# A change to a kernel

A Trainium2 kernel in Tile for eight cores. Each change is traced through the code before it is run; then its result is given, and at the end why.

## The inputs

From the reference program:

~~~python
D_MODEL = 2048
BATCH = 1
SEQ = 256
DEPTH = 1
N_META = 16
ATTN_HEADS = 8
ATTN_HEAD_DIM = 128
D_ATTN = ATTN_HEADS * ATTN_HEAD_DIM
D_SSM = D_MODEL // 2
SSM_GROUP = 16
SSM_GROUPS = D_SSM // SSM_GROUP
SSM_STATE = 64
D_FF = 5632
CONV_WIDTH = 3
Q_BLOCK = 128
EPS = 1e-6
IN_SPLITS = [D_ATTN, D_ATTN, D_ATTN, ATTN_HEADS, D_SSM, D_MODEL, D_MODEL]
N_IN = sum(IN_SPLITS)
IN_OFFSETS = [int(o) for o in np.cumsum(IN_SPLITS)[:-1]]
kernel_name = "hybrid_s5_forgetting_attn_convffn"
_drawn_inputs = setup_float32
def setup_float32(seed: int = 0) -> dict:
    key = jax.random.key(0)
    ks = jax.random.split(key, 24)
    nrm = lambda k, s, sc: jax.random.normal(k, s, jnp.float32) * sc
    Dp = DEPTH
    n_idx = jnp.arange(SSM_STATE, dtype=jnp.float32)
    return {
        "x": nrm(ks[0], (BATCH, SEQ, D_MODEL), 1.0),
        "meta": nrm(ks[1], (N_META, D_MODEL), 1.0),
        "g_mix": 1.0 + nrm(ks[2], (Dp, D_MODEL), 0.01),
        "w_in": nrm(ks[3], (Dp, D_MODEL, N_IN), D_MODEL ** -0.5),
        "b_f": jax.random.uniform(ks[4], (Dp, ATTN_HEADS), jnp.float32, 1.0, 6.0),
        "lam_re": -0.5 + nrm(ks[5], (Dp, SSM_GROUPS, SSM_STATE), 0.01),
        "lam_im": math.pi * n_idx + nrm(ks[6], (Dp, SSM_GROUPS, SSM_STATE), 0.01),
        "log_dt": jax.random.uniform(ks[7], (Dp, SSM_GROUPS), jnp.float32, math.log(1e-3), math.log(1e-1)),
        "b_re": nrm(ks[8], (Dp, SSM_GROUPS, SSM_STATE, SSM_GROUP), (2 * SSM_GROUP) ** -0.5),
        "b_im": nrm(ks[9], (Dp, SSM_GROUPS, SSM_STATE, SSM_GROUP), (2 * SSM_GROUP) ** -0.5),
        "c_re": nrm(ks[10], (Dp, SSM_GROUPS, SSM_GROUP, SSM_STATE), (2 * SSM_STATE) ** -0.5),
        "c_im": nrm(ks[11], (Dp, SSM_GROUPS, SSM_GROUP, SSM_STATE), (2 * SSM_STATE) ** -0.5),
        "d_skip": nrm(ks[12], (Dp, D_SSM), 1.0),
        "w_glu": nrm(ks[13], (Dp, D_SSM, 2 * D_MODEL), D_SSM ** -0.5),
        "w_attn_o": nrm(ks[14], (Dp, D_ATTN, D_MODEL), D_ATTN ** -0.5),
        "w_out": nrm(ks[15], (Dp, D_MODEL, D_MODEL), D_MODEL ** -0.5),
        "g_ffn": 1.0 + nrm(ks[16], (Dp, D_MODEL), 0.01),
        "w_up": nrm(ks[17], (Dp, D_MODEL, 2 * D_FF), D_MODEL ** -0.5),
        "conv_w": nrm(ks[18], (Dp, CONV_WIDTH, D_FF), CONV_WIDTH ** -0.5),
        "conv_b": nrm(ks[19], (Dp, D_FF), 0.01),
        "w_down": nrm(ks[20], (Dp, D_FF, D_MODEL), D_FF ** -0.5),
        "g_final": 1.0 + nrm(ks[21], (D_MODEL,), 0.01),
    }
def setup_float32(seed=0):
    import zlib
    import numpy as np
    out = dict(_drawn_inputs(seed))
    spreads = {}
    factors = {'g_mix': 8.0,
     'lam_re': 64.0,
     'lam_im': 38.68,
     'log_dt': 38.832,
     'b_re': 54.008,
     'b_im': 53.864,
     'c_re': 54.44,
     'c_im': 54.864,
     'g_ffn': 32.797,
     'conv_b': 45.794,
     'g_final': 30.56}
    for name, (base, spread) in spreads.items():
        noise = np.random.default_rng([zlib.crc32(name.encode()), seed]).standard_normal(out[name].shape)
        drawn = base * np.exp(spread * noise) if base else spread * noise
        out[name] = __import__('jax').numpy.asarray(drawn.astype(out[name].dtype))
    for name, factor in factors.items():
        out[name] = (out[name] * factor).astype(out[name].dtype)
    return out
def setup_inputs():
    return {k: jnp.asarray(v).astype(jnp.bfloat16) for k, v in setup_float32(0).items()}
~~~

## The kernel

This version passes the check below. Parts that the changes do not touch are left out, as marked.

~~~python
import math
from concourse import mybir
import concourse.bass as bass
BF = mybir.dt.bfloat16
F32 = mybir.dt.float32
AF = mybir.ActivationFunctionType
OP = mybir.AluOpType
AX = mybir.AxisListType
GR = [list(range(8))]
ALL = ("core_a", "core_b", "hbm")
L = 272
T0 = 14
NT = 258
NU = 256
D = 2048
EPS = 1e-6
MAGIC = 12582912.0
TWO_PI = 2.0 * math.pi
# ... lines 19 to 40 left out
def kernel(tc, ins, outs):
    nc = tc.nc
    V, S, G, T, SY = nc.vector, nc.scalar, nc.gpsimd, nc.tensor, nc.sync
# ... lines 44 to 47 left out
    w_up = ins["w_up"][0]
# ... lines 49 to 51 left out
    with (
        tc.manual_schedule(),
        tc.sbuf_pool(name="wts", bufs=1) as wp,
        tc.sbuf_pool(name="cst", bufs=1) as cp,
        tc.sbuf_pool(name="act", bufs=1) as ap,
        tc.sbuf_pool(name="tmp", bufs=2) as tp,
        tc.psum_pool(name="pacc", bufs=7) as pa,
        tc.psum_pool(name="pss", bufs=1) as pss,
    ):
        def psum(name, dt=F32, shape=None):
            return pa.tile(shape or [128, 512], dt, name=name, tag="pa")
        table = S.preload_act_table_set
        act = S.activation
        Yr = ap.tile([128, 8, NT], BF, name="Yr")
        Or = ap.tile([128, 8, NT], BF, name="Or")
        Mr = [ap.tile([128, 8, 260], BF, name=f"Mr{j}") for j in range(2)]
        Hr = [ap.tile([128, 8, 260], BF, name=f"Hr{j}") for j in range(2)]
        SSr = [ap.tile([8, 130], F32, name=f"SSr{j}") for j in range(2)]
        xT = ap.tile([128, 16, L], BF, name="xT")
        Ar = [Yr[:, :, 0:NU], Or[:, :, 0:NU], Mr[0][:, :, 0:NU], Mr[1][:, :, 0:NU]]
        Ar += [xT[:, 0:8, 0:NU], xT[0:64, 8:16, 0:NU]]
        recvs = [Yr, Or, *Mr, *Hr, *SSr, xT]
        with tc.collective(replica_groups=GR, shared_outs=[r[:] for r in recvs], sems=16) as cc:
            sems = iter(cc.sems)
            def bcast(dst, src, pat="R p f -> S p R f"):
                sem = next(sems)
                inc = cc.remote_dma_broadcast_einops(dst, src, remote_sem=sem, repeat=pat)
                cc.wait_inc(sem, inc, acquire=[dst])
            X = [ap.tile([128, D], BF, name=f"X{b}") for b in range(2)]
            SY.dma_start(out=X[0][:], in_=x[0:128, :])
            SY.dma_start(out=X[1][:], in_=x[128:256, :])
            ldt = cp.tile([8, 1], BF, name="ldt")
            S.dma_start(out=ldt[:], in_=ins["log_dt"][0].rearrange("(g o) -> g o", o=1))
            lam = cp.tile([8, 2, 64], BF, name="lam")
            S.dma_start(out=lam[:, 0, :], in_=ins["lam_re"][0])
            S.dma_start(out=lam[:, 1, :], in_=ins["lam_im"][0])
            rows = cp.tile([16, 128], BF, name="rows")
            S.dma_start(out=rows[:], in_=ins["g_mix"][0].rearrange("(k p) -> k p", p=128))
            Xm = Mr[0][0:16].rearrange("p r f -> p (r f)")[:, 0:D]
            S.dma_start(out=Xm, in_=ins["meta"][:, :])
            xm8 = cp.tile([128, 256], BF, name="xm8")
            S.dma_start(out=xm8[:], in_=ins["meta"][:, :].rearrange("t (c f) -> (t c) f", f=256))
            table("natural_log_exp_and_others")
            pid = SY.partition_id()
            def wslice(w, off, n):
                return w[:, bass.ds(pid * n + off, n)].rearrange("(k p) n -> p k n", p=128)
            Wuk = wp.tile([128, 16, 256], BF, name="Wuk", tag="t1")
            Wu, Wk = Wuk[:, :, 0:128], Wuk[:, :, 128:256]
            SY.dma_start(out=Wu, in_=wslice(w_in, 3080, 128))
            SY.dma_start(out=Wk, in_=wslice(w_in, 1024, 128))
            Wqv = wp.tile([128, 16, 257], BF, name="Wqv", tag="t2")
            Wq, Wv = Wqv[:, :, 0:128], Wqv[:, :, 128:257]
            SY.dma_start(out=Wq, in_=wslice(w_in, 0, 128))
            SY.dma_start(out=Wv[:, :, 0:128], in_=wslice(w_in, 2048, 128))
            SY.dma_start(out=Wv[:, :, 128:129], in_=wslice(w_in, 3072, 1))
            bfc = cp.tile([128, 1], BF, name="bfc")
            bff = cp.tile([128, 1], F32, name="bff")
            SY.dma_start(out=bfc[:], in_=ins["b_f"][0:1, 0:1].to_broadcast([128, 1]))
            Wa = wp.tile([128, 16, 256], BF, name="Wa", tag="wa")
            SY.dma_start(out=Wa[:], in_=wslice(w_in, 4104, 256))
            Wb = wp.tile([128, 16, 256], BF, name="Wb", tag="wb")
            SY.dma_start(out=Wb[:], in_=wslice(w_in, 6152, 256))
            Wo = wp.tile([128, 8, 256], BF, name="Wo")
            SY.dma_start(out=Wo[:], in_=ins["w_attn_o"][0].rearrange("(k p) n -> p k n", p=128))
            onesf = cp.tile([128, 128], F32, name="onesf")
            V.memset(onesf[:], 1.0)
            onesL = cp.tile([128, L], BF, name="onesL")
# ... lines 119 to 121 left out
            G.affine_select(out=idf[:], in_=onesf[:], compare_op=OP.is_equal, fill=0.0, base=0, pattern=[[-1, 128]], channel_multiplier=1)
# ... lines 123 to 125 left out
            G.dma_start(out=brow[:, 0], in_=ins["b_re"][0].rearrange("g p c -> p g c"))
            G.dma_start(out=brow[:, 1], in_=ins["b_im"][0].rearrange("g p c -> p g c"))
            crow = cp.tile([128, 2, 64], BF, name="crow")
            G.dma_start(out=crow[:, 0], in_=ins["c_re"][0].rearrange("g c p -> (g c) p"))
            G.dma_start(out=crow[:, 1], in_=ins["c_im"][0].rearrange("g c p -> (g c) p"))
            ti = cp.tile([128, L], F32, name="ti")
            G.iota(ti[:], pattern=[[1, L]], base=0, channel_multiplier=0, allow_small_or_imprecise_dtypes=True)
            gmask = cp.tile([128, 8], BF, name="gmask")
            gm1 = cp.tile([128, 8], BF, name="gm1")
            G.affine_select(out=gm1[:], in_=onesL[:, 0:8], compare_op=OP.is_ge, fill=0.0, base=0, pattern=[[-16, 8]], channel_multiplier=1)
            G.affine_select(out=gmask[:], in_=gm1[:], compare_op=OP.is_ge, fill=0.0, base=15, pattern=[[16, 8]], channel_multiplier=-1)
            msel = cp.tile([128, 16], F32, name="msel")
            ms1 = cp.tile([128, 16], F32, name="ms1")
            G.affine_select(out=ms1[:], in_=onesf[:, 0:16], compare_op=OP.is_ge, fill=0.0, base=0, pattern=[[-8, 16]], channel_multiplier=1)
            G.affine_select(out=msel[:], in_=ms1[:], compare_op=OP.is_ge, fill=0.0, base=7, pattern=[[8, 16]], channel_multiplier=-1)
            epsc = cp.tile([128, 1], F32, name="epsc")
            V.memset(epsc[:], EPS)
            hpi = cp.tile([128, 1], F32, name="hpi")
            V.memset(hpi[:], math.pi / 2)
# ... lines 145 to 148 left out
            ss = cp.tile([128, 3], F32, name="ss")
            V.memset(ss[:], 1.0)
            fz = cp.tile([128, 3], F32, name="fz")
            V.memset(fz[:], 0.0)
            Utri = cp.tile([128, L], BF, name="Utri")
            G.affine_select(out=Utri[:], in_=onesL[:], compare_op=OP.is_ge, fill=0.0, base=0, pattern=[[1, L]], channel_multiplier=-1)
            cmask = cp.tile([128, 128], BF, name="cmask")
            G.affine_select(out=cmask[:], in_=zer[:], compare_op=OP.is_ge, fill=NEG, base=0, pattern=[[-1, 128]], channel_multiplier=1)
            W1 = ap.tile([128, 8 * 144], BF, name="W1", tag="W1")
            W2 = ap.tile([128, 8 * 144], BF, name="W2", tag="W2")
            G.memset(W1[:], 0.0)
            G.memset(W2[:], 0.0)
            gm = cp.tile([128, 16], F32, name="gm")
            pt = psum("pt", BF, [128, 16])
            T.transpose(pt[:], rows[:], idb[0:16, 0:16])
            V.tensor_copy(gm[:], pt[:])
            SY.dma_start(out=rows2[2:3, :], in_=ins["d_skip"][:, :])
            SY.dma_start(out=rows2[0:2, :], in_=ins["g_ffn"][0].rearrange("(k p) -> k p", p=128))
            cwf = ins["conv_w"][0].rearrange("j (a p) -> (j a) p", p=64)
            cbf = ins["conv_b"][0].rearrange("(a p) -> a p", p=64)
            SY.dma_start(out=rows2[3:36, 0:64], in_=cwf)
            SY.dma_start(out=rows2[3:35, 64:128], in_=cwf[1:33])
            SY.dma_start(out=rows2[36:47, 0:64], in_=cbf)
# ... lines 172 to 177 stand in the diff
            sc = cp.tile([8, 12, 64], F32, name="sc")
            lr, li = lam[:, 0, :], lam[:, 1, :]
            V.tensor_scalar(sc[:, 0], lr, dt[:], None, op0=OP.mult)
            V.tensor_scalar(sc[:, 1], li, dt[:], 1.0 / TWO_PI, op0=OP.mult, op1=OP.mult)
            V.tensor_scalar(sc[:, 2], sc[:, 1], MAGIC, MAGIC, op0=OP.add, op1=OP.subtract)
            th = prow[:, 0, 0]
            V.tensor_tensor(th, sc[:, 1], sc[:, 2], op=OP.subtract)
            mag = prow[:, 1, 0]
            act(mag, sc[:, 0], AF.Exp)
            V.tensor_copy(prow[:, 0, 1], th)
# ... lines 188 to 211 stand in the diff
            def x_tr(kk):
                px = psum("px", BF, [128, 2, L])
                for k in range(2):
                    for b, (o, n) in enumerate(TB):
                        T.transpose(px[:, k, o:o + n], XB[b][:, 128 * (2 * kk + k):128 * (2 * kk + k) + 128], idb[0:n, 0:n])
                PX.append(px)
            def x_hi(k):
                S.activation(xT[:, k, :], PX[k // 2][:, k % 2], AF.Copy, scale=gm[:, k:k + 1])
            def x_lo(k):
                V.scalar_tensor_tensor(xL[:, k, :], PX[k // 2][:, k % 2], gm[:, k:k + 1], xT[:, k, :], op0=OP.mult, op1=OP.subtract)
            rsl = cp.tile([128, 3], F32, name="rsl")
            rsc = cp.tile([128, 3], F32, name="rsc")
            R = cp.tile([128, L], F32, name="R")
            S12 = [ap.tile([128, 1032], BF, name=f"S{j}", tag=f"s{j}") for j in range(2)]
# ... lines 226 to 231 stand in the diff
                    PT = cp.tile([128, 4, 8], F32, name="PT")
                    pP = psum("pP", F32, [128, 4, 8])
                    for j in range(2):
                        T.transpose(pP[:, j, :], prow[:, j].rearrange("g a p -> g (a p)"), idf[0:8, 0:8])
# ... lines 236 to 241 stand in the diff
                        T.transpose(pB[:, j], brow[:, j].rearrange("p g c -> p (g c)"), idb[0:64, 0:64])
                    BT = cp.tile([128, 2, 2, 64], BF, name="BT")
                    V.tensor_copy(BT[:, 0], pB[:])
                    V.tensor_copy(BT[:, 1, 0], pB[:, 1])
                    V.tensor_scalar(BT[:, 1, 1], pB[:, 0], -1.0, None, op0=OP.mult)
                    expand(0)
                if kk == 3:
# ... lines 249 to 271 stand in the diff
                    dg = tp.tile([128, 128], F32, name="dg", tag="dg", bufs=3)
                    V.tensor_scalar(dg[0:n, 0:n], idf[0:n, 0:n], rsc[0:n, b:b + 1], None, op0=OP.mult)
                    T.matmul(pR[:, o:o + n], lhsT=onesf[0:n, :], rhs=dg[0:n, 0:n], start=True, stop=True)
                V.tensor_copy(R[:], pR[:, 0:L])
            stream = []
            def fill(n):
                while n > 0 and stream:
                    n -= stream.pop(0)()
            def proj(w, c0, n, t0, nt, done, fine=False):
                box = []
                def step(src, k, start, stop):
                    def go():
                        if start:
                            box.append(psum("ps"))
                        T.matmul(box[0][0:n, 0:nt], lhsT=w[:, k, c0:c0 + n], rhs=src[:, k, t0:t0 + nt], start=start, stop=stop)
                        if stop:
                            done(box[0])
                        return 1
                    return go
                a = [step(xT, k, k == 0, k == 15 and not fine) for k in range(16)]
                b = [step(xL, k, False, k == 15) for k in range(16)] if fine else []
                return a, b
            uT = ap.tile([128, L], BF, name="uT")
            PU = []
            stream += proj(Wu, 0, 128, 0, L, PU.append)[0]
            kT = ap.tile([128, 2, L], BF, name="kT")
            qT = ap.tile([128, 2, NT], BF, name="qT")
            def k_done(ps):
                kf = tp.tile([128, L], F32, name="kf", tag="tf", bufs=6)
                V.tensor_tensor(kf[:], ps[:, 0:L], R[:], op=OP.mult)
                S.activation(kT[:, 0], kf[:], AF.Copy)
                V.tensor_tensor(kT[:, 1], kf[:], kT[:, 0], op=OP.subtract)
            def q_done(ps):
                qf = tp.tile([128, NT], F32, name="qf", tag="tf", bufs=6)
                V.scalar_tensor_tensor(qf[:], ps[:, 0:NT], 128.0 ** -0.5, R[:, T0:L], op0=OP.mult, op1=OP.mult)
                S.activation(qT[:, 0], qf[:], AF.Copy)
# ... lines 308 to 325 stand in the diff
                def step(k):
                    def go():
                        if k == 0 and b == 0:
                            V.tensor_copy(bff[:], bfc[:])
                        if k == 0:
                            box.append(psum("pv"))
                        pv = box[0]
                        T.matmul(pv[0:n, 0:129], lhsT=xT[:, k, o:o + n], rhs=Wv[:, k, :], start=(k == 0), stop=(k == 15))
                        if k == 15:
                            S.activation(Vt[0:n, b], pv[0:n, 0:128], AF.Copy, scale=rsc[0:n, b:b + 1])
                            V.tensor_scalar(fz[0:n, b:b + 1], pv[0:n, 128:129], rsc[0:n, b:b + 1], bff[0:n], op0=OP.mult, op1=OP.add)
                        return 0.5
                    return go
# ... lines 339 to 352 stand in the diff
                p1 = psum("p1")
                p2 = psum("p2")
                T.matmul(p2[:, 0:L], lhsT=S12[1][:, g], rhs=uT[:], start=True, stop=True)
                T.matmul(p1[:, 0:L], lhsT=S12[0][:, g], rhs=uT[:], start=True, stop=True)
                p2s = tp.tile([128, L], BF, name="p2s", tag="tb", bufs=8)
                S.activation(p2s[:], p2[:, 0:L], AF.Copy)
                ra = tp.tile([128, L], F32, name="ra", tag="tf", bufs=6)
                rb = tp.tile([128, L], F32, name="rb", tag="tf", bufs=6)
                V.tensor_tensor(ra[:], p1[:, 0:L], COS[:, g], op=OP.mult)
                G.tensor_tensor(rb[:], p2s[:], SIN[:, g], op=OP.mult)
# ... lines 363 to 372 stand in the diff
                return gc
# ... lines 374 to 416 stand in the diff
                pP2 = psum("pP2", F32, [128, 2, 8])
                for j in range(2):
                    T.transpose(pP2[:, j, :], prow[:, 2 + j].rearrange("g a p -> g (a p)"), idf[0:8, 0:8])
                V.tensor_copy(PT[:, 2:4], pP2[:])
                pC = psum("pC", BF, [128, 2, 128])
# ... lines 422 to 435 stand in the diff
                V.scalar_tensor_tensor(lf[:, 0], fz[:], -1.0, fz[:], op0=OP.mult, op1=OP.min)
                act(lf[:, 1], lf[:, 0], AF.Exp)
                act(lf[:, 1], lf[:, 1], AF.Ln, bias=onesf[:, 0:1])
                V.tensor_scalar(lf[:, 2], fz[:], -1.0, 0.0, op0=OP.mult, op1=OP.max)
                V.tensor_tensor(lf[:, 3], lf[:, 1], lf[:, 2], op=OP.add)
                V.tensor_copy(hl[:, 0], lf[:, 3])
                V.tensor_tensor(hl[:, 1], lf[:, 3], hl[:, 0], op=OP.subtract)
            blocks = [(14, 2, 16), (16, 128, 144), (144, 128, 272)]
            order = (2, 1, 0)
            oT = ap.tile([128, NT], BF, name="oT")
            PSC, MX, PP = {}, {}, {}
            def scores():
                for qi in order:
                    q0, nq, nk = blocks[qi]
                    qs = q0 - T0
                    psc = PSC[qi] = psum("psc")
                    for a_, b_ in ((0, 0), (1, 0), (0, 1)):
                        T.matmul(psc[0:nq, 0:nk], lhsT=qT[:, a_, qs:qs + nq], rhs=kT[:, b_, 0:nk], start=(a_ + b_ == 0), stop=False)
                    T.matmul(psc[0:nq, nk - nq:nk], lhsT=idb[0:nq, 0:nq], rhs=cmask[0:nq, 0:nq], start=False, stop=False)
            def softmax_in():
                for qi in order:
# ... lines 457 to 459 left out
                    for b, o, n in kb:
                        for j in range(2):
                            T.matmul(psc[0:nq, o:nk], lhsT=hl[0:n, j, b:b + 1].to_broadcast([n, nq]), rhs=Utri[0:n, 0:nk - o], start=False, stop=(b == kb[-1][0] and j == 1))
                for qi in order:
                    q0, nq, nk = blocks[qi]
                    psc = PSC[qi]
                    mx = MX[qi] = tp.tile([128, 4], F32, name="mx", tag="mx", bufs=3)
                    V.reduce_max(mx[0:nq, 0:1], psc[0:nq, 0:nk], axis=AX.X)
                    V.tensor_scalar(mx[0:nq, 1:2], mx[0:nq, 0:1], -1.0, None, op0=OP.mult)
                    P = PP[qi] = tp.tile([128, L], BF, name="P", tag="tb", bufs=8)
                    act(P[0:nq, 0:nk], psc[0:nq, 0:nk], AF.Exp, bias=mx[0:nq, 1:2], accum_out=mx[0:nq, 2:3])
            def softmax_out(order):
                for qi in order:
                    q0, nq, nk = blocks[qi]
                    qs = q0 - T0
                    mx, P = MX[qi], PP[qi]
                    kb = [(b, o, n) for b, (o, n) in enumerate(TB) if o < nk]
                    V.reciprocal(mx[0:nq, 3:4], mx[0:nq, 2:3])
                    V.tensor_scalar(P[0:nq, 0:nk], P[0:nq, 0:nk], mx[0:nq, 3:4], None, op0=OP.mult)
                    pT = psum("pT", BF, [128, 3, 128])
                    PTs = tp.tile([128, 3, 128], BF, name="PTs", tag="PTs")
                    fill(10)
                    for b, o, n in kb:
                        T.transpose(pT[0:n, b, 0:nq], P[0:nq, o:o + n], idb[0:nq, 0:nq])
                    for b, o, n in kb:
                        S.activation(PTs[0:n, b, 0:nq], pT[0:n, b, 0:nq], AF.Copy)
                    fill(5)
                    po = psum("po")
                    for b, o, n in kb:
                        T.matmul(po[:, 0:nq], lhsT=Vt[0:n, b], rhs=PTs[0:n, b, 0:nq], start=(b == 0), stop=(b == kb[-1][0]))
                    iot = S.activation(oT[:, qs:qs + nq], po[:, 0:nq], AF.Copy)
                return iot
            GC = {}
            for g in range(8):
# ... lines 494 to 519 stand in the diff
            T.transpose(pt2[:], rows2[:], idb[0:64, 0:64])
            V.tensor_copy(dsk[:], pt2[:, 2:3])
            pc = cp.tile([128, 64], F32, name="pc")
            V.tensor_copy(pc[:], pt2[:])
            gffn, cw0, cb0 = 0, 3, 36
            yf = tp.tile([128, NT], F32, name="yf", tag="tf", bufs=6)
            V.scalar_tensor_tensor(yf[:], uT[:, T0:L], dsk[:], py[:, 0:NT], op0=OP.mult, op1=OP.add)
            yT = ap.tile([128, NT], BF, name="yT")
            table("gelu_apprx_tanh_and_others")
            igelu = act(yT[:], yf[:], AF.Gelu_apprx_tanh)
            bcast(Yr[:], yT[:])
            iot = softmax_out((1, 0))
            bcast(Or[:], oT[:])
# ... lines 533 to 539 stand in the diff
            xo = ap.tile([128, 2, 256], BF, name="xo")
            xo2 = ap.tile([2, 256], BF, name="xo2")
            SY.dma_start(out=xo[:], in_=x[:, bass.ds(pid * 256, 256)].rearrange("(b p) c -> p b c", p=128))
# ... lines 543 to 556 stand in the diff
            mT = [ap.tile([128, 2, n], BF, name=f"mT{h}") for h, (o, n) in enumerate(HALF)]
            def gemm(dst, w, c0, src, o, n):
                for j in range(2):
                    for k in range(8):
                        T.matmul(dst[:, j], lhsT=w[:, k, c0 + 128 * j:c0 + 128 * j + 128], rhs=src[:, k, o:o + n], start=(k == 0), stop=(k == 7))
            for h, (o, n) in enumerate(HALF):
                pyb = psum("pyb")[:, 0:2 * n].rearrange("p (j t) -> p j t", j=2)
                gemm(pyb, Wy, 256, Yr, o, n)
                syb = tp.tile([128, 2, n], BF, name="syb", tag="tb", bufs=8)
                act(syb[:], pyb, AF.Sigmoid)
                V.tensor_tensor(syb[:], syb[:], sga[:, :, o:o + n], op=OP.mult)
                pya = psum("pya")[:, 0:2 * n].rearrange("p (j t) -> p j t", j=2)
                gemm(pya, Wy, 0, Yr, o, n)
                t1 = tp.tile([128, 2, n], F32, name="t1", tag="tf", bufs=6)
                V.tensor_tensor(t1[:], pya, syb[:], op=OP.mult)
                pat = psum("pat")[:, 0:2 * n].rearrange("p (j t) -> p j t", j=2)
                gemm(pat, Wo, 0, Or, o, n)
                t2 = tp.tile([128, 2, n], F32, name="t2", tag="tf", bufs=6)
                V.tensor_tensor(t2[:], pat, sgb[:, :, o:o + n], op=OP.mult)
                V.tensor_tensor(mT[h][:], t1[:], t2[:], op=OP.add)
                bcast(Mr[h][:, :, 0:2 * n], mT[h][:].rearrange("p j t -> p (j t)"))
            xoT = ap.tile([128, 2, NT], BF, name="xoT")
            for j in range(2):
                pxo = psum("pxo", BF, [128, NT])
                T.transpose(pxo[:, 0:2], xo2[:, 128 * j:128 * j + 128], idb[0:2, 0:2])
                for b in range(2):
                    T.transpose(pxo[:, 2 + 128 * b:130 + 128 * b], xo[:, b, 128 * j:128 * j + 128], idb[:])
                V.tensor_copy(xoT[:, j], pxo[:])
            hT = ap.tile([128, 2, NT], F32, name="hT", tag="s0")
            hg = [ap.tile([128, 2, n], BF, name=f"hg{h}") for h, (o, n) in enumerate(HALF)]
            R2 = ap.tile([128, NT], F32, name="R2", tag="W1")
            table("natural_log_exp_and_others")
            sqs = []
            def hs_of(h, o, n):
                hs = tp.tile([128, 2, n], BF, name="hs", tag="tb", bufs=8)
                S.activation(hs[:], hT[:, :, o:o + n], AF.Square)
                return hs
            for h, (o, n) in enumerate(HALF):
                ph = psum("ph")[:, 0:2 * n].rearrange("p (j t) -> p j t", j=2)
                for j in range(2):
                    for r in range(8):
                        for jj in range(2):
                            T.matmul(ph[:, j], lhsT=Wt[:, 2 * r + jj, 128 * j:128 * j + 128], rhs=Mr[h][:, r, jj * n:jj * n + n], start=(jj == 0 and r == 0), stop=(jj == 1 and r == 7))
                V.tensor_tensor(hT[:, :, o:o + n], ph, xoT[:, :, o:o + n], op=OP.add)
                for j in range(2):
                    ihg = V.tensor_scalar(hg[h][:, j], hT[:, j, o:o + n], pc[:, gffn + j:gffn + j + 1], None, op0=OP.mult)
                bcast(Hr[h][:, :, 0:2 * n], hg[h][:].rearrange("p j t -> p (j t)"))
                sqs.append(hs_of(h, o, n))
            for h, (o, n) in enumerate(HALF):
                hs = sqs[h]
                psq = psum("psq")
                for j in range(2):
                    T.matmul(psq[:, 0:n], lhsT=ones, rhs=hs[:, j], start=(j == 0), stop=(j == 1))
                ssrow = tp.tile([1, 130], F32, name="ssrow", tag="tf", bufs=6)
                V.tensor_copy(ssrow[:, 0:n], psq[0:1, 0:n])
                bcast(SSr[h][:, 0:n], ssrow[:, 0:n], "R p f -> S (R p) f")
            hK = ap.tile([128, 2, 256], F32, name="hK", tag="s1")
            for b in range(2):
                phk = psum("phk")
                for j in range(2):
                    T.transpose(phk[:, 128 * j:128 * j + 128], hT[:, j, 2 + 128 * b:130 + 128 * b], idf[:])
                V.tensor_copy(hK[:, b], phk[:, 0:256])
            after(load_up(8)[0], ihg)
            Wmix = wp.tile([128, 16, 128], BF, name="Wmix")
            wdv = ins["w_down"][0].rearrange("(r f) n -> f r n", r=8)
            Wd = []
            for i, tag in enumerate(("t2", "wa", "wb")):
                t = wp.tile([128, 16, 257 if tag == "t2" else 256], BF, name=f"Wd{i}", tag=tag)
                for j in range(2):
                    Wd.append(t[0:128 if 2 * i + j < 5 else 64, 8 * j:8 * j + 8, 0:256])
            def load_down(i, gate):
                after(SY.dma_start(out=Wd[i], in_=wdv[128 * i:128 * i + Wd[i].shape[0]]), gate)
            def r2_chain():
                pR2 = psum("pR2")
                for h, (o, n) in enumerate(HALF):
                    T.matmul(pR2[:, o:o + n], lhsT=onesf[0:8, :], rhs=SSr[h][:, 0:n], start=True, stop=True)
                R2l = tp.tile([128, NT], F32, name="R2l", tag="tf", bufs=6)
                act(R2l[:], pR2[:, 0:NT], AF.Ln, scale=1.0 / D, bias=epsc[:])
                act(R2[:], R2l[:], AF.Exp, scale=-0.5)
                table("silu_and_others")
            def up(dst, lhs, h, u):
# ... lines 638 to 640 left out
                for jj in range(2):
                    for r in range(8):
                        T.matmul(dst[:, o:o + n - skip], lhsT=lhs(2 * r + jj), rhs=Hr[h][:, r, jj * n + skip:jj * n + n], start=(jj == 0 and r == 0), stop=(jj == 1 and r == 7))
            def wcol(i, u):
                if i == 5:
                    return lambda k: Wmix[:, k]
                t, c = (Wup[0], 128 * i) if i < 2 else (Wup[1], 128 * i - 256)
                return lambda k: t[:, k, u, c:c + 128]
            groups = [(0, 1), (2,), (3,), (4,), (5,)]
            for grp in groups:
                pgs = {}
                if grp == (4,):
                    for u in range(2):
                        G.tensor_copy(Wmix[:, :, 64 * u:64 * u + 64], Wup[1][:, :, u, 384:448])
                for h in range(2):
                    if h == 1 and grp == groups[0]:
                        r2_chain()
                    for i in grp:
                        for u in range(2 if i < 5 else 1):
                            if h == 0:
                                pgs[i, u] = psum(f"pu{u}")
                            up(pgs[i, u], wcol(i, u), h, u)
                for i in grp:
                    n = 128 if i < 5 else 64
                    gT = tp.tile([128, NT], BF, name="gT", tag="tb", bufs=8)
                    V.tensor_tensor(gT[:], pgs[i, 0][:, 0:NT], R2[:], op=OP.mult)
                    uu = tp.tile([128, NU], BF, name="uu", tag="tb", bufs=8)
                    c1 = tp.tile([128, NU], F32, name="c1", tag="tf", bufs=6)
                    cw = lambda j: pc[0:n, cw0 + 11 * j + 2 * i:cw0 + 11 * j + 2 * i + 1]
                    V.tensor_scalar(c1[0:n], gT[0:n, 2:NT], cw(2), pc[0:n, cb0 + 2 * i:cb0 + 2 * i + 1], op0=OP.mult, op1=OP.add)
                    V.scalar_tensor_tensor(c1[0:n], gT[0:n, 1:NT - 1], cw(1), c1[0:n], op0=OP.mult, op1=OP.add)
                    V.scalar_tensor_tensor(c1[0:n], gT[0:n, 0:NU], cw(0), c1[0:n], op0=OP.mult, op1=OP.add)
                    sl = tp.tile([128, NU], BF, name="sl", tag="tb", bufs=8)
                    act(sl[0:n], c1[0:n], AF.Silu)
                    if i < 5:
                        V.tensor_tensor(uu[:], pgs[i, 1][:, 0:NU], R2[:, 2:NT], op=OP.mult)
                    else:
                        S.activation(uu[0:64], gT[64:128, 2:NT], AF.Copy)
# ... lines 679 to 708 left out
~~~

## The check

Each version is built for the chip and then run in the instruction-level simulator with its race detector on. The run must end, and the outputs must be finite and agree with the reference within bounds. A version can fail by a data race, a semaphore race, a deadlock, NaN or inf, wrong values, a read of memory that it has not written, or a refusal by the build. The simulator fills memory that was never written with NaN and refuses most reads of bytes that still belong to an earlier tile. Tile gives a tile its slot at its first write; tiles of one tag take their slots in the order in which the code first writes them, while other ready work may be reordered; a deadlock over slots is found when the kernel is built. The race detector takes semaphore waits and drains, with what follows from them, as order. Queue order serves between TensorE's matmuls and transposes, except in the row-tile case below; on another engine it does not order a compute instruction's write after an earlier compute instruction's read, whatever the distance. It also counts as data races, when nothing orders them, two engines on one PSUM bank and 32-partition quadrant, reads included; two matmuls from different row tiles of one tiling mode into one bank and quadrant; and two Pool instructions in which different Q7 cores both read or both write the same 16 partitions, the cores being counted from each operand's start partition. A wait on an engine's compute instruction covers its earlier compute instructions. Most reads of SBUF or PSUM bytes last written under another tensor's name are refused, padding included.

## Change 1, to the kernel above

~~~diff
--- before.py
+++ after.py
@@ -172,6 +172,12 @@
             SY.dma_start(out=rows2[36:46, 64:128], in_=cbf[1:11])
             gfb = cp.tile([128, 256], BF, name="gfb")
             SY.dma_start(out=gfb[:], in_=ins["g_final"][:].rearrange("(o n) -> o n", o=1).to_broadcast([128, 256]))
+            cA = cp.tile([128, 2, 64], BF, name="cA")
+            cB = cp.tile([128, 2, 64], BF, name="cB")
+            G.tensor_copy(cA[:, 0], crow[:, 0])
+            G.tensor_scalar(cA[:, 1], crow[:, 1], -1.0, 1.0, op0=OP.mult, op1=OP.mult)
+            G.tensor_scalar(cB[:, 0], crow[:, 1], -1.0, 1.0, op0=OP.mult, op1=OP.mult)
+            G.tensor_scalar(cB[:, 1], crow[:, 0], -1.0, 1.0, op0=OP.mult, op1=OP.mult)
             dt = cp.tile([8, 1], F32, name="dt")
             act(dt[:], ldt[:], AF.Exp)
             prow = cp.tile([8, 4, 2, 64], F32, name="prow")
@@ -188,24 +194,19 @@
             V.tensor_copy(prow[:, 1, 1], mag)
             COS = ap.tile([128, 8, L], BF, name="COS")
             SIN = ap.tile([128, 8, L], BF, name="SIN")
-            turns = []
+            pre = wp.tile([128, 16, 2, 448], BF, name="pre", tag="wup1")
+            pre = pre[:].rearrange("p k u n -> p (k u n)")[:, 0:32 * L].bitcast(F32).rearrange("p (c s g t) -> p c s g t", c=4, s=2, g=2)
             def turn_a(c):
-                xt = tp.tile([128, 2, L], F32, name="xt", tag="xt", bufs=2)
                 for g in range(2):
-                    G.tensor_scalar(xt[:, g], ti[:], PT[:, 0, 2 * c + g:2 * c + g + 1], 1.0, op0=OP.mult, op1=OP.mult)
-                turns.append([xt])
+                    G.tensor_scalar(pre[:, c, 0, g], ti[:], PT[:, 0, 2 * c + g:2 * c + g + 1], 1.0, op0=OP.mult, op1=OP.mult)
             def turn_b(c):
-                rt = tp.tile([128, 2, L], F32, name="rt", tag="rt", bufs=2)
-                V.tensor_scalar(rt[:], turns[c][0][:], MAGIC, MAGIC, op0=OP.add, op1=OP.subtract)
-                turns[c].append(rt)
+                V.tensor_scalar(pre[:, c, 1], pre[:, c, 0], MAGIC, MAGIC, op0=OP.add, op1=OP.subtract)
             def turn_c(c):
-                xt, rt = turns[c]
-                G.tensor_tensor(xt[:], xt[:], rt[:], op=OP.subtract)
+                G.tensor_tensor(pre[:, c, 0], pre[:, c, 0], pre[:, c, 1], op=OP.subtract)
             def table_chunk(c):
-                xt, rt = turns[c]
-                S.activation(rt[:], xt[:], AF.Abs)
-                act(SIN[:, 2 * c:2 * c + 2], xt[:], AF.Sin, scale=TWO_PI)
-                act(COS[:, 2 * c:2 * c + 2], rt[:], AF.Sin, scale=-TWO_PI, bias=hpi[:])
+                S.activation(pre[:, c, 1], pre[:, c, 0], AF.Abs)
+                act(SIN[:, 2 * c:2 * c + 2], pre[:, c, 0], AF.Sin, scale=TWO_PI)
+                act(COS[:, 2 * c:2 * c + 2], pre[:, c, 1], AF.Sin, scale=-TWO_PI, bias=hpi[:])
             xL = ap.tile([128, 16, L], BF, name="xL", tag="xL")
             XB = [Xm, X[0], X[1]]
             PX = []
@@ -226,6 +227,11 @@
             S12 = [t[:, 0:1024].rearrange("p (g s) -> p g s", g=8) for t in S12]
             def expand(j):
                 G.tensor_tensor(S12[j], BT[:, j].rearrange("p a s -> p (a s)").unsqueeze(1).to_broadcast([128, 8, 128]), gmask[:].unsqueeze(2).to_broadcast([128, 8, 128]), op=OP.mult)
+            junk = [t[:].rearrange("p r f -> p (r f)")[:, 0:D] for t in (Hr[0], Hr[1])]
+            s8 = cp.tile([128, 1], F32, name="s8")
+            act(Mr[1][:, 0, 0:256], xm8[:], AF.Square, accum_out=s8[:])
+            def sq_x(b):
+                V.scalar_tensor_tensor(junk[b], X[b][:], 1.0, X[b][:], op0=OP.mult, op1=OP.mult, accum_out=ss[:, 1 + b:2 + b])
             for kk in range(8):
                 x_tr(kk)
                 if kk == 0:
@@ -236,6 +242,10 @@
                     V.tensor_copy(PT[:, 0:2], pP[:, 0:2])
                     turn_a(0)
                     turn_a(1)
+                    V.tensor_tensor(sc[:, 10:12], lam[:], lam[:], op=OP.mult)
+                    V.tensor_scalar(sc[:, 6], mag, 1.0, None, op0=OP.subtract)
+                    V.tensor_tensor(sc[:, 8], sc[:, 10], sc[:, 11], op=OP.add)
+                    V.reciprocal(sc[:, 8], sc[:, 8])
                 if kk == 1:
                     pB = psum("pB", BF, [128, 2, 64])
                     for j in range(2):
@@ -249,23 +259,27 @@
                     turn_b(0)
                     turn_b(1)
                     turn_c(0)
+                    turn_a(2)
                     expand(1)
                     turn_c(1)
+                    turn_a(3)
+                    turn_b(2)
+                    turn_c(2)
+                    sq_x(1)
+                    sq_x(0)
+                if kk == 2:
+                    pm8 = psum("pm8")
+                    T.matmul(pm8[0:16, 0:1], lhsT=msel[:], rhs=s8[:], start=True, stop=True)
+                    V.tensor_copy(ss[0:16, 0:1], pm8[0:16, 0:1])
                 x_hi(2 * kk)
                 x_hi(2 * kk + 1)
-                x_lo(2 * kk)
-                x_lo(2 * kk + 1)
-            junk, junk2 = [t[:].rearrange("p r f -> p (r f)")[:, 0:D] for t in (Hr[0], Hr[1])]
-            s8 = cp.tile([128, 1], F32, name="s8")
-            act(junk, X[0][:], AF.Square, accum_out=ss[:, 1:2])
-            act(Mr[1][:, 0, 0:256], xm8[:], AF.Square, accum_out=s8[:])
-            V.scalar_tensor_tensor(junk2, X[1][:], 1.0, X[1][:], op0=OP.mult, op1=OP.mult, accum_out=ss[:, 2:3])
-            def rms_a():
-                pm8 = psum("pm8")
-                T.matmul(pm8[0:16, 0:1], lhsT=msel[:], rhs=s8[:], start=True, stop=True)
-                V.tensor_copy(ss[0:16, 0:1], pm8[0:16, 0:1])
-                act(rsl[:], ss[:], AF.Ln, scale=1.0 / D, bias=epsc[:])
-                act(rsc[:], rsl[:], AF.Exp, scale=-0.5)
+                if kk < 4:
+                    x_lo(2 * kk)
+                    x_lo(2 * kk + 1)
+            turn_b(3)
+            turn_c(3)
+            act(rsl[:], ss[:], AF.Ln, scale=1.0 / D, bias=epsc[:])
+            act(rsc[:], rsl[:], AF.Exp, scale=-0.5)
             def rms_b():
                 pR = psum("pR")
                 for b, (o, n) in enumerate(TB):
@@ -308,18 +322,15 @@
                 V.tensor_tensor(qT[:, 1], qf[:], qT[:, 0], op=OP.subtract)
             kh, kl = proj(Wk, 0, 128, 0, L, k_done, True)
             qh, ql = proj(Wq, 0, 128, T0, NT, q_done, True)
+            fill(12)
+            rms_b()
             stream += kh + qh
-            fill(28)
-            rms_a()
-            fill(14)
-            rms_b()
+            fill(4)
             V.tensor_tensor(uT[:], PU[0][:, 0:L], R[:], op=OP.mult)
             table("trig_and_small")
-            table_chunk(0)
             act(sc[:, 3], th, AF.Sin, scale=TWO_PI)
             act(sc[:, 4], th, AF.Sin, scale=math.pi)
-            stream += kl + ql
-            fill(6)
+            table_chunk(0)
             Vt = ap.tile([128, 3, 128], BF, name="Vt")
             def v_steps(b, o, n):
                 box = []
@@ -339,14 +350,15 @@
                 return [step(k) for k in range(16)]
             for b, (o, n) in enumerate(TB):
                 stream += v_steps(b, o, n)
+            stream += kl + ql
             sga = ap.tile([128, 2, NT], BF, name="sga")
             sgb = ap.tile([128, 2, NT], BF, name="sgb")
             tgs = []
             for w in (Wa, Wb):
-                tg = tp.tile([128, 2, L], F32, name="tg", tag="xt")
+                tg = tp.tile([128, 2, NT], F32, name="tg", tag="tg")
                 tgs.append(tg)
                 for j in range(2):
-                    stream += proj(w, 128 * j, 128, T0, NT, lambda ps, tg=tg, j=j: V.tensor_tensor(tg[:, j, 0:NT], ps[:, 0:NT], R[:, T0:L], op=OP.mult))[0]
+                    stream += proj(w, 128 * j, 128, T0, NT, lambda ps, tg=tg, j=j: V.tensor_tensor(tg[:, j], ps[:, 0:NT], R[:, T0:L], op=OP.mult))[0]
             py = pss.tile([128, 512], F32, name="py")
             RA = {}
             def scan_in(g):
@@ -363,10 +375,8 @@
                 G.tensor_tensor(ra[:], ra[:], rb[:], op=OP.add)
                 RA[g] = ra
             def scan_mid(g):
-                some(3)
                 gs = tp.tile([128, L], BF, name="gs", tag="tb", bufs=8)
                 V.tensor_tensor_scan(gs[:], PT[:, 1, g:g + 1].to_broadcast([128, L]), RA[g][:], 0.0, op0=OP.mult, op1=OP.add)
-                some(2)
                 gc = tp.tile([128, 2, L], BF, name="gc", tag="gc", bufs=4)
                 V.tensor_tensor(gc[:, 0], gs[:], COS[:, g], op=OP.mult)
                 V.tensor_tensor(gc[:, 1], gs[:], SIN[:, g], op=OP.mult)
@@ -374,43 +384,34 @@
             def scan_out(g, gc):
                 T.matmul(py[:, 0:NT], lhsT=W1[:, 128 * g:128 * g + 128], rhs=gc[:, 0, T0:L], start=(g == 0), stop=False)
                 T.matmul(py[:, 0:NT], lhsT=W2[:, 128 * g:128 * g + 128], rhs=gc[:, 1, T0:L], start=False, stop=(g == 7))
-            scan_in(0)
-            scan_in(1)
-            turn_a(2)
-            turn_b(2)
-            turn_c(2)
-            table_chunk(1)
-            cA = cp.tile([128, 2, 64], BF, name="cA")
-            cB = cp.tile([128, 2, 64], BF, name="cB")
             nr, aim = sc[:, 6], sc[:, 7]
+            zz = sc[:, 9:11]
             todo = [
-                lambda: V.tensor_copy(cA[:, 0], crow[:, 0]),
-                lambda: V.tensor_scalar(cA[:, 1], crow[:, 1], -1.0, None, op0=OP.mult),
-                lambda: V.tensor_scalar(cB[:, 0], crow[:, 1], -1.0, None, op0=OP.mult),
-                lambda: V.tensor_scalar(cB[:, 1], crow[:, 0], -1.0, None, op0=OP.mult),
-                lambda: V.tensor_tensor(sc[:, 8], lr, lr, op=OP.mult),
-                lambda: V.tensor_tensor(sc[:, 9], li, li, op=OP.mult),
-                lambda: V.tensor_tensor(sc[:, 8], sc[:, 8], sc[:, 9], op=OP.add),
-                lambda: V.reciprocal(sc[:, 8], sc[:, 8]),
-                lambda: V.tensor_scalar(sc[:, 6], mag, 1.0, None, op0=OP.subtract),
                 lambda: V.tensor_tensor(sc[:, 5], sc[:, 4], sc[:, 4], op=OP.mult),
+                lambda: V.tensor_tensor(aim, mag, sc[:, 3], op=OP.mult),
                 lambda: V.tensor_tensor(sc[:, 5], sc[:, 5], mag, op=OP.mult),
-                lambda: V.scalar_tensor_tensor(sc[:, 6], sc[:, 5], -2.0, sc[:, 6], op0=OP.mult, op1=OP.add),
-                lambda: V.tensor_tensor(sc[:, 7], mag, sc[:, 3], op=OP.mult),
-                lambda: V.tensor_tensor(sc[:, 9], nr, lr, op=OP.mult),
-                lambda: V.tensor_tensor(sc[:, 10], aim, li, op=OP.mult),
-                lambda: V.tensor_tensor(sc[:, 9], sc[:, 9], sc[:, 10], op=OP.add),
-                lambda: V.tensor_tensor(prow[:, 2, 0], sc[:, 9], sc[:, 8], op=OP.mult),
-                lambda: V.tensor_tensor(sc[:, 11], aim, lr, op=OP.mult),
-                lambda: V.tensor_tensor(sc[:, 10], nr, li, op=OP.mult),
-                lambda: V.tensor_tensor(sc[:, 11], sc[:, 11], sc[:, 10], op=OP.subtract),
-                lambda: V.tensor_tensor(prow[:, 3, 0], sc[:, 11], sc[:, 8], op=OP.mult),
+                lambda: V.scalar_tensor_tensor(nr, sc[:, 5], -2.0, nr, op0=OP.mult, op1=OP.add),
+                lambda: V.tensor_tensor(sc[:, 0:2], sc[:, 6:8], lam[:], op=OP.mult),
+                lambda: V.tensor_tensor(sc[:, 2], nr, li, op=OP.mult),
+                lambda: V.tensor_tensor(sc[:, 3], aim, lr, op=OP.mult),
+                lambda: V.tensor_tensor(sc[:, 9], sc[:, 0], sc[:, 1], op=OP.add),
+                lambda: V.tensor_tensor(sc[:, 10], sc[:, 3], sc[:, 2], op=OP.subtract),
+                lambda: V.tensor_tensor(prow[:, 2:4, 0], zz, sc[:, 8:9].to_broadcast([8, 2, 64]), op=OP.mult),
                 lambda: V.tensor_copy(prow[:, 2:4, 1], prow[:, 2:4, 0]),
             ]
+            lows = [lambda k=k: x_lo(k) for k in range(8, 16)]
+            todo = [f for i in range(11) for f in (todo[i:i + 1] + lows[i:i + 1])]
             def some(n):
                 for _ in range(min(n, len(todo))):
                     todo.pop(0)()
-            fill(4)
+            some(7)
+            scan_in(0)
+            fill(8)
+            some(4)
+            scan_in(1)
+            fill(8)
+            some(8)
+            table_chunk(1)
             CT = cp.tile([128, 2, 8, 16], F32, name="CT")
             za = cp.tile([128, 4, 8, 16], F32, name="za")
             def out_proj():
@@ -422,14 +423,12 @@
                 T.transpose(pC[:, 0], cA[:].rearrange("q a p -> q (a p)"), idb[:])
                 T.transpose(pC[:, 1], cB[:].rearrange("q a p -> q (a p)"), idb[:])
                 S.activation(CT[:].rearrange("p a g c -> p a (g c)"), pC[:], AF.Copy)
-                zre = PT[:, 2, :].unsqueeze(2).to_broadcast([128, 8, 16])
-                zim = PT[:, 3, :].unsqueeze(2).to_broadcast([128, 8, 16])
-                V.tensor_tensor(za[:, 0], CT[:, 0], zre, op=OP.mult)
-                V.tensor_tensor(za[:, 1], CT[:, 1], zim, op=OP.mult)
-                V.tensor_tensor(za[:, 2], CT[:, 1], zre, op=OP.mult)
-                V.tensor_tensor(za[:, 3], CT[:, 0], zim, op=OP.mult)
-                V.tensor_tensor(W1[:].rearrange("p (g x) -> p g x", x=144)[:, :, 0:16], za[:, 0], za[:, 1], op=OP.add)
-                V.tensor_tensor(W2[:].rearrange("p (g x) -> p g x", x=144)[:, :, 0:16], za[:, 2], za[:, 3], op=OP.subtract)
+                zre = PT[:, 2, :].unsqueeze(1).unsqueeze(3).to_broadcast([128, 2, 8, 16])
+                zim = PT[:, 3, :].unsqueeze(1).unsqueeze(3).to_broadcast([128, 2, 8, 16])
+                V.tensor_tensor(za[:, 0:2], CT[:], zre, op=OP.mult)
+                V.tensor_tensor(za[:, 2:4], CT[:], zim, op=OP.mult)
+                V.tensor_tensor(W1[:].rearrange("p (g x) -> p g x", x=144)[:, :, 0:16], za[:, 0], za[:, 3], op=OP.add)
+                V.tensor_tensor(W2[:].rearrange("p (g x) -> p g x", x=144)[:, :, 0:16], za[:, 1], za[:, 2], op=OP.subtract)
             lf = cp.tile([128, 4, 3], F32, name="lf")
             hl = cp.tile([128, 2, 3], BF, name="hl")
             def log_f():
@@ -494,26 +493,22 @@
                 GC[g] = scan_mid(g)
                 if g == 0:
                     table_chunk(2)
-                    turn_a(3)
-                    turn_b(3)
-                    turn_c(3)
-                if g == 2:
+                if g == 1:
                     table_chunk(3)
                     table("natural_log_exp_and_others")
                 if g + 2 < 8:
                     scan_in(g + 2)
-                if g == 3:
-                    some(100)
+                if g == 1:
                     out_proj()
                 if g == 5:
                     log_f()
                     scores()
-                fill(11)
+                fill(13)
                 if g == 6:
                     softmax_in()
                 if g == 7:
                     softmax_out((2,))
-                for o in {4: (0, 1, 2), 5: (3, 4), 6: (5,), 7: (6, 7)}.get(g, ()):
+                for o in {2: (0, 1, 2)}.get(g, (g,) if g > 2 else ()):
                     scan_out(o, GC[o])
             dsk = cp.tile([128, 1], F32, name="dsk")
             pt2 = psum("pt2", BF, [128, 64])
@@ -533,7 +528,15 @@
             table("sigmoid_and_others")
             fill(1000)
             for tg, dst in zip(tgs, (sga, sgb)):
-                act(dst[:], tg[:, :, 0:NT], AF.Sigmoid)
+                act(dst[:], tg[:], AF.Sigmoid)
+            def upslice(c0, n, u):
+                return w_up[:, bass.ds(pid * 704 + c0 + 5632 * u, n)].rearrange("(k p) n -> p k n", p=128)
+            Wup = []
+            for c0, n in ((0, 256), (256, 448)):
+                t = wp.tile([128, 16, 2, n], BF, name=f"Wup{c0}", tag="wup0" if c0 == 0 else "wup1")
+                Wup.append(t)
+            for u in range(2):
+                SY.dma_start(out=Wup[0][:, :, u], in_=upslice(0, 256, u))
             Wy = ap.tile([128, 8, 544], BF, name="Wy", tag="xL")
             SY.dma_start(out=Wy[:, :, 0:256], in_=wslice(w_glu, 0, 256))
             SY.dma_start(out=Wy[:, :, 256:512], in_=wslice(w_glu, 2048, 256))
@@ -543,14 +546,6 @@
             SY.dma_start(out=xo2[:], in_=ins["meta"][14:16, bass.ds(pid * 256, 256)])
             Wt = wp.tile([128, 16, 256], BF, name="Wt", tag="t1")
             SY.dma_start(out=Wt[:], in_=ins["w_out"][0].rearrange("(k p) n -> p k n", p=128))
-            def upslice(c0, n, u):
-                return w_up[:, bass.ds(pid * 704 + c0 + 5632 * u, n)].rearrange("(k p) n -> p k n", p=128)
-            Wup = []
-            for c0, n in ((0, 256), (256, 448)):
-                t = wp.tile([128, 16, 2, n], BF, name=f"Wup{c0}")
-                Wup.append(t)
-            for u in range(2):
-                SY.dma_start(out=Wup[0][:, :, u], in_=upslice(0, 256, u))
             def load_up(k0):
                 return [SY.dma_start(out=Wup[1][:, k0:k0 + 8, u], in_=upslice(256, 448, u)[:, k0:k0 + 8]) for u in range(2)]
             after(load_up(0)[0], iot)
~~~

### Trace

1. Hunks in order.
- cA and cB move up to Pool, reading `crow`.
- `xt`/`rt` become one tile `pre`, tag "wup1", seen as F32 [128, c=4, s=2, g=2, 272].
- Squares of X go to V through `sq_x`, junk in Hr[0] and Hr[1]; the xm8 square moves up.
- In loop kk: early `sc` products, turn_a..c for chunks 2 and 3, `pm8` at kk == 2; x_lo only for kk < 4.
- rms_a is dissolved; the fills become 12 and 4.
- The stream order becomes Wu, kh, qh, v, kl, ql, gates.
- `tg` gets its own tag at width NT.
- `todo` is rewritten and interleaved with x_lo(8..15); fills of 8 and 8 stand before the g loop.
- W1/W2 are formed from paired products.
- In the g loop: table chunks 2 and 3 at g = 0, 1; out_proj at g = 1; fill(13); a new scan_out schedule.
- Wup gets tags wup0 and wup1, and its first load moves up.

2. `pre`: a partition holds 16*2*448 = 14336 BF elements. The slice 32*272 = 8704 BF gives 4352 F32, and 4*2*2*272 = 4352, so the shape fits. turn_a writes plane s=0, turn_b writes s=1 from it, turn_c subtracts into s=0, and table_chunk puts Abs into s=1. Chunk 3: turn_a(3) at kk == 1; turn_b(3) and turn_c(3) after the loop; table_chunk(3) at g == 1. Writers precede readers. Wup[1] takes the slot at `load_up(0)`, traced after the last table_chunk, so the slot is free by then.

3. Pool operands: `crow`, cA, cB, `pre` and `ti` are all in SBUF, and all start at partition 0. Core k keeps partitions 16k..16k+15 of each instruction, so no different core touches the same partitions. This group closes.

4. Statistics: `sq_x` writes ss columns 1 and 2, and pm8 fills ss[0:16, 0]. s8 comes from the `act(Mr[1]...)` line ahead of the loop. The Ln of `ss` follows all three. The memset of 1.0 covers column 0 beyond row 16. junk needs 2048 of Hr's 2080 elements.

5. Small algebra: nr = mag-1-2*mag*sin², from sc[:,6] and sc[:,5]. sc[:,0:2] = (nr*lr, aim*li); sc 2 and 3 = nr*li, aim*lr; sc 9 = sum, sc 10 = aim*lr-nr*li; both are scaled by sc 8, which the kk == 0 block computed. This matches the old pair. za: 0 = CT0*zre, 1 = CT1*zre, 2 = CT0*zim, 3 = CT1*zim. W1 = za0+za3 and W2 = za1-za2 equal the old sums.

6. PSUM: are seven "pa" banks enough with x_lo(8..15) delayed? PX[4..7] hold four banks, the Wu accumulator a fifth, pR a sixth. `some(7)` runs f0,l0,f1,l1,f2,l2,f3, so x_lo(8) and x_lo(9) free PX[4] before scan_in(0). With PX[5..7], p1, p2 and ps_k that makes six. `some(4)` brings x_lo(11) and x_lo(12); `some(8)` the rest, as 7+4+8 = 19 = 11+8. The count stays within seven.

7. xL: x_lo(8..15) are all traced before the g loop, while kl, the first reader of xL, is consumed much later. That order is sound.

8. scan_out: g == 2 issues 0, 1, 2; then 3..7 singly. W1/W2 are written by out_proj at g == 1. At g == 2 three gc tiles are live against bufs=4. start at 0 and stop at 7 each occur once.

9. Does the new stream order still deliver kT, qT and fz in time? Units: Wu 16, kh 16, qh 16, v 48 steps of 0.5 = 24, kl 16, ql 16, gates 64. `fill(12)` and `fill(4)` consume exactly Wu, so PU[0] exists for uT. The two `fill(8)` consume kh. The loop then starts at qh.

10. Loop by hand, cumulative units after each `fill(13)`:
- g=0: 13 (inside qh).
- g=1: 26 (qh ends at 16; v at 10).
- g=2: 39 (v at 23).
- g=3: 52 (v ends at 40; kl at 12).
- g=4: 65 (kl ends at 56; ql at 9 of 16).
k_done therefore runs at g=4, and fz is complete at g=3, so `log_f()` is served.

11. At g == 5, `log_f()` and `scores()` stand before `fill(13)`. scores issues `T.matmul(psc[0:nq, 0:nk], lhsT=qT[:, a_, qs:qs + nq], ...)`. qT is written only in `q_done`, which runs on the ql step with stop, k == 15, at unit 72. Only 65 are spent, so seven ql steps are still in the list.

12. Could another fill stand between? scan_in, scan_mid, table_chunk and out_proj hold no fill in the printed lines, and the new scan_mid lost even its `some`. softmax_out's fills come at g == 7. No fill closes the gap of seven.

13. Was the old count enough? Wu, kh and qh were finished by 28+14+6 = 48; then kl+ql+v = 56 against 4+5*11 = 59. The old version had three to spare; the new one needs 16+24+16+16 = 72 against 65.

14. Consequence: the score matmuls are traced before any write of qT, both planes. Dependency tracking goes by program order, so no wait on the later S and V writes can exist for these reads; those writes become write-after-read instead. The TensorE queue also holds the matmuls ahead of the last ql matmuls, since `tc.manual_schedule()` keeps the written order here and MATMULs run in the queue's order by the Trainium skill's TensorE page, so qT cannot be filled first. The read meets bytes never written under qT's name.

15. Remaining places: tg at width NT matches its only reader. The SBUF total shrinks: xt and rt gave up 8704 bytes, tg costs 4160. Wup[0] loading earlier meets no older tile in its tag.

16. Ranking: one fault is found, certain on every schedule: scores at g = 5 reads qT seven units before q_done. The forecast is a read of unwritten memory; a refusal by the build or NaN from the fill would be the same fault seen elsewhere.

Verdict before the run: it reads memory that it has not written, or goes out of bounds (chance of passing: 4 in 100).

### Result

The version read memory that it had not written, or went out of bounds.

~~~text
concourse.bass_interp.WorkerFailure: Worker process crashed during simulation: 1 (exit code 1), 2 (exit code 1), 3 (exit code 1), 4 (exit code 1), 5 (exit code 1), 6 (exit code 1), 7 (exit code 1), 8 (exit code 1)
Worker 1 raised RuntimeError: Attempt to read data for sbuf tensor qT_368 (id: 70) accessed memory that's uninitialized
(The other workers' errors are in this exception's `raised`, and on stderr.)
~~~

## Trying a fix

Steps 9 to 14 found it: the message's `qT_368` (id: 70) is the tile `qT`, read by `scores()` at g == 5 after 65 loop units, while `q_done` needs 72. A repair must trace the seven missing `ql` steps before `scores()`. The g == 5 `fill(13)` supplies them if it comes first.

~~~diff
--- before.py
+++ after.py
@@ -503,6 +503,7 @@
                 if g == 5:
                     log_f()
+                fill(13)
+                if g == 5:
                     scores()
-                fill(13)
                 if g == 6:
                     softmax_in()
~~~

The g == 5 fill now reaches 78 units, so `q_done` at 72 has written both planes of `qT` before the scores, and `kT` and `fz` are complete already. One gate accumulator and three `psc` tiles then hold four of seven banks, and `softmax_in` still follows at g == 6. The remaining risk is a second fault in the large change that the early crash hid, most likely in left-out lines or in an unforeseen race. Chance of passing: 86 in 100.

The patched version passed the check.

The pass confirms that the seven `ql` steps had to be traced before `scores()`. The patch cures the fault, since the reads of `qT` now follow its writes in the code; it was not run on a chip. It keeps the whole change, but the score matmuls now also queue behind six gate steps, at 78 units, which they do not need. No other printed consumer stands ahead of its steps.

## Why change 1 failed

Tile orders a read only after writes that stand ahead of it in the code: `scores()` could wait for nothing that a later `ql` step would write. Before the change `kl` and `ql` stood ahead of the v steps, so `q_done` came at 32 of the 59 units traced before `scores()`. The 56 of step 13 also counts the v steps, which `log_f()` needs. A chip would be harmed: the score matmuls would use stale bytes (not run).

The trace in hindsight. Steps 10 and 11 decided it: 65 units spent against 72, recounted and right. Step 13's old margin also holds. Step 2 is false in "turn_a(3) at kk == 1": that call stands under `if kk == 3:`; its conclusion about writers and readers is unaffected. Step 1 is loose in putting "turn_a..c for chunks 2 and 3" in loop kk: `turn_b(3)` and `turn_c(3)` stand after that loop, as step 2 says. The 8704 and 4160 bytes of step 15 agree with the code. The result settles the doubt in step 16: the build let the version through, and the simulator refused the read. The trace named no second fault, and the patched version showed none.

To carry over. When work moves between a hand-metered filler list and the points that consume its results, recount the units ahead of each consumer, using the list's new order and the fills traced before it.
